# A change to a kernel

A Trainium2 kernel in Tile. Each change is traced through the code before it is run; then its result is given, and at the end why.

## The inputs

From the reference program:

~~~python
D_MODEL = 1024
BATCH = 1
SEQ = 512
DEPTH = 1
DEC_BATCH = 8
DEC_SEQ = 1
PAST_LEN = 2048
PAGE_SIZE = 128
N_HEADS = 16
HEAD_DIM = D_MODEL // N_HEADS
N_KV_HEADS = 4
GROUP = N_HEADS // N_KV_HEADS
KV_W = N_KV_HEADS * HEAD_DIM
D_CONV = D_MODEL
CONV_WIDTH = 31
D_FF = 4 * D_MODEL
CMP_STRIDE = 16
CMP_LEN = 2 * CMP_STRIDE
SLC_BLOCK = 64
SLC_RATIO = SLC_BLOCK // CMP_STRIDE
N_SEL = 16
WINDOW = 512
NSA_Q_BLOCK = 16
EPS = 1e-6
IN_SIZES = (2 * D_CONV, N_HEADS * HEAD_DIM) + (KV_W,) * 6 + (3 * N_HEADS, D_MODEL, D_MODEL)
IN_OFFSETS = tuple(int(v) for v in np.cumsum(IN_SIZES)[:-1])
D_IN = sum(IN_SIZES)
F32 = jnp.float32
kernel_name = "hybrid_conformer_nsa_decode_step"
~~~

The reference program's inputs, by name, type and shape:

~~~text
x_prompt: float32 [1, 512, 1024]
x_sample: float32 [8, 1, 1024]
cache_cmp_kv: float32 [1, 160, 128, 2, 4, 64]
cache_slc_kv: float32 [1, 160, 128, 2, 4, 64]
state_win_kv: float32 [1, 8, 512, 2, 4, 64]
state_conv: float32 [1, 8, 30, 1024]
page_table: int32 [8, 16]
ln1_g: float32 [1, 1024]
w_in: float32 [1, 1024, 6704]
cmp_pos: float32 [1, 32, 2, 64]
cmp_w: float32 [1, 32, 2]
cmp_w1: float32 [1, 2, 64, 64]
cmp_w2: float32 [1, 2, 64, 64]
conv_w: float32 [1, 31, 1024]
conv_b: float32 [1, 1024]
conv_ln_g: float32 [1, 1024]
conv_ln_b: float32 [1, 1024]
w_conv_pw: float32 [1, 1024, 1024]
w_out: float32 [1, 1024, 1024]
ln2_g: float32 [1, 1024]
w_up: float32 [1, 1024, 4096]
w_down: float32 [1, 4096, 1024]
lnf_g: float32 [1024]
~~~

## The kernel

This version passes the check below. Parts that the changes do not touch are left out, as marked.

~~~python
from contextlib import ExitStack, nullcontext
import numpy as np
import concourse.bass as bass
import concourse.tile as tile
from concourse import mybir
from concourse.bass import ds
from concourse._compat import with_exitstack
F32 = mybir.dt.float32
F32R = mybir.dt.float32r
I32 = mybir.dt.int32
AF = mybir.ActivationFunctionType
OP = mybir.AluOpType
AX = mybir.AxisListType
PSUM = bass.MemoryType.PSUM
P = 128
NP_ = 512
NB = 8
T = NP_ + NB
HT = T - 2 * P
HS = (slice(0, 2 * P), slice(2 * P, T))
D = 1024
KD = D // P
NH = 16
NKV = 4
HD = 64
CW = 31
FF = 4096
EPS = 1e-6
FILL = 3000
TL_S = True
KTS_B, SG_B, U1, Y1, UP1 = 4, 6, 2, 2, 2
SC_D = (0, 1)
PS1 = {"pss": 2, "pst": 2, "pso": 1, "psp": 1}
PS2 = {"psx": 4, "psy": 2}
PS3 = {"psd": 4, "pst": 4}
PP_B, DH_B, TQ_B, PT_B, BM_B = 4, 2, 1, 3, 1
SORDER = (8, 9, 0, 1, 2, 3, 4, 5, 6, 7)
LOW2 = lambda nc: nc.vector
CG_B, QK_B, NPB = 4, 1, 2
CONV_D = (0, 1, 2, 3, 4, 5, 6, 7)
CONV_S, W_V2 = (), 20
PT_A = (0, 1)
RT_E = lambda nc: nc.gpsimd
PRI_C, PRI_S, PRI_V, W_V = 2000, 500, 300, 40
GF_E = lambda nc: nc.gpsimd
PARTS = ((0, 4), (4, 7), (7, 8))
PRI_H, PRI_U, CV1 = 200, 0, 8
WR_B, RT_B, VT_B = 3, 5, 1
DUP_E = lambda nc: nc.scalar
PFIRST, MRG = True, True
U_AT, V_AT = 175, 191
U_EARLY = (48, 72, 0, 0)
POOL_P, PROJ_D = True, False
W_P, W_D, W_S, W_D2, W_C, W_U = 50, 70, 130, 12, 64, 12
WIN_E = lambda nc: nc.gpsimd
BIG = 1e30
FLOOR = 1e25
QS = -(HD ** -0.5)
C_U = 0
C_Q = 2048
C_KC, C_VC, C_KS, C_VS, C_KW, C_VW = (3072 + 256 * i for i in range(6))
C_NG = 4608
C_GC = 4656
C_GA = 5680
def shape_constants():
    f = np.float32
    c = {}
    c["ident"] = np.eye(P, dtype=f)
    p = np.arange(P)
    dist = p[:, None] + 384 - np.arange(512)[None, :]
    c["dbase"] = np.where(dist >= 0, dist, BIG).astype(f)
    t = (np.arange(4)[:, None] * P + p[None, :]).T
    dist = t[:, :, None] - (16 * np.arange(32) + 31)[None, None, :]
# ... lines 74 to 89 left out
    c["scb"] = np.tile(scb, (4, 1)).astype(f)
# ... lines 91 to 99 left out
    c["lt"] = np.broadcast_to((n[None, :] < n[:, None]).astype(f), (32, 30, 30)).copy()
    c["iof"] = np.concatenate([(p % 8 * 4)[:, None] + np.arange(4)[None, :], p[:, None] // 8 == np.arange(16)[None, :],
                               (p % 32 * 2)[:, None] + np.arange(2)[None, :], p[:, None] // 32 == np.arange(4)[None, :],
                               (p[:, None, None] // 64 == np.arange(2)[None, :, None]).repeat(16, 2).reshape(P, 32)
# ... lines 104 to 110 left out
def hybrid_layer(ctx: ExitStack, tc: tile.TileContext, I, C, O):
    nc = tc.nc
    (o_yp, o_ys, o_cmp_p, o_cmp_s, o_slc_p, o_slc_s, o_win_p, o_win_s, o_conv_p, o_conv_s) = O
    w_in = I["w_in"][0]
    w_pw = I["w_conv_pw"][0]
    w_out = I["w_out"][0]
    w_up = I["w_up"][0]
    w_down = I["w_down"][0]
    xp = I["x_prompt"][0]
    xs = I["x_sample"].rearrange("b s d -> (b s) d")
    state_win = I["state_win_kv"][0].rearrange("b l j h d -> b l (j h d)")
    state_conv = I["state_conv"][0]
    kv_tok = lambda a: a[0, 0].rearrange("(t p) j h d -> p t j h d", p=P)
    act, dve, pool, pe = nc.scalar, nc.vector, nc.gpsimd, nc.tensor
    def f32(ap):
        return ap.bitcast(F32)
    def area(name, bufs=1, side="left"):
        st = ExitStack()
        return st, st.enter_context(tc.tile_pool(name=name, bufs=bufs, side=side, reuse_waits="tile"))
    consts = ctx.enter_context(tc.tile_pool(name="consts", bufs=1))
# ... lines 131 to 136 left out
    PS = {}
    def phase(key, name, bufs):
        st = ctx.enter_context(ExitStack())
        pool_ = st.enter_context(tc.tile_pool(name=name, bufs=1, space=PSUM, reuse_waits="tile"))
        for tag, n in bufs.items():
            PS[tag] = pool_, n
        PS[key] = st
    def pstile(shape, name, tag):
        pool_, n = PS[tag]
        return pool_.tile(shape, F32, name=name, tag=tag, bufs=n)
    def psd(name="psd"):
        return pstile([P, HT], name, "psd")
    def pss(shape, name="pss"):
        return pstile(shape, name, "pss")
    def pst(shape, name="pst"):
        return pstile(shape, name, "pst")
    def psj(shape, name="psj"):
        return pstile(shape, name, "psd" if PROJ_D else "pst")
    def psp(shape, name="psp"):
        return pstile(shape, name, "psp")
    def pso(shape, name="pso"):
        return pstile(shape, name, "pso")
    def psx(shape, name="psx"):
        return pstile(shape, name, "psx")
    def psy(shape, name="psy"):
        return pstile(shape, name, "psy")
    phase("d", "psd", {"psd": 2})
    phase("x", "ps1", PS1)
    def const(shape, name, dt=F32):
        return consts.tile(shape, dt, name=name)
    def hold(shape, name, dt=F32):
        return keep.tile(shape, dt, name=name)
    ini, init = area("init")
    def once(shape, name, dt=F32):
        return init.tile(shape, dt, name=name)
    def bcast(ap, n):
        return bass.AP(tensor=ap.tensor, offset=ap.offset, ap=[[0, P], [1, n]])
    def newton(r, v, tmp):
        dve.tensor_mul(tmp, r, r)
        dve.tensor_mul(tmp, tmp, v)
        dve.tensor_scalar(tmp, tmp, -0.5, 1.5, op0=OP.mult, op1=OP.add)
        dve.tensor_mul(r, r, tmp)
    xts = []
    for j in range(4):
        xt = once([P, D], f"xt{j}")
        nc.sync.dma_start(xt, xp[P * j:P * j + P])
        xts.append(xt)
    xt = once([P, D], "xt4")
    nc.sync.dma_start(xt[:NB], xs)
    xts.append(xt)
    ident = const([P, P], "ident")
    nc.scalar.dma_start(ident, C["ident"])
    g1b = once([P, D], "g1b")
    nc.scalar.dma_start(g1b, bcast(I["ln1_g"], D))
    sqs = [once([P, D], f"sq{j}") for j in range(2)]
    ones = const([P, P], "ones")
    pool.memset(ones, 1.0 / D)
    pti = once([P, NB, 16], "pti", I32)
    nc.scalar.dma_start(pti.rearrange("p b a -> p (b a)"), bcast(I["page_table"], 16 * NB))
    iof = once([P, 59], "iof")
    nc.scalar.dma_start(iof, C["iof"])
    ptf = once([P, NB], "ptf")
    pta = once([P, NB, 16], "pta")
    gix = const([P, NB, 4], "gix", I32)
    ptc = once([P, NB, 4], "ptc")
    gic = ckp.tile([P, NB, 4, 2], I32, name="gic")
    gib = const([P, 4], "gib", I32)
    pm = once([P, 192], "pm")
    wq = once([P, 2, 8], "wq")
    wqb = once([P, 2], "wqb")
    wpa = ckp.tile([P, 4, 2, 32], F32, name="wpa")
    wpb = ckp.tile([P, 2, P], F32, name="wpb")
    vr = once([40, P], "vr")
    wc = const([P, 32, 2], "wc")
    wp = once([32, 2], "wp")
    pos2 = once([32, 2, 2, HD], "pos2")
    w1bd = ckp.tile([P, 2, P], F32, name="w1bd")
    w2r = once([P, 2, P], "w2r")
    pool.memset(w1bd, 0.0)
    pool.memset(w2r, 0.0)
    w2bd = ckp.tile([P, 2, P], F32, name="w2bd")
    cwr = once([CW, D], "cwr")
    slope = plp.tile([P, NH], F32, name="slope")
    dbase = plp.tile([P, 512], F32, name="dbase")
    dcmp = plp.tile([P, 4, 32], F32, name="dcmp")
    vT = const([P, 40], "vT")
    g2v, cbv, lgv, lbv, g1v = (vT[:, 8 * i:8 * i + 8] for i in range(5))
    half_ln = const([P, 16], "half_ln")
    cwT = const([P, KD, CW], "cwT")
    pev = const([P, 2], "pev")
    def small_loads():
        nc.sync.dma_start(wc, bcast(I["cmp_w"], 64).rearrange("p (w j) -> p w j", j=2))
        nc.sync.dma_start(wp, I["cmp_w"][0])
        nc.sync.dma_start(pm, C["pm"])
        cw_ = I["cmp_w"]
        for s in range(2):
            nc.sync.dma_start(wq[:, s], bass.AP(tensor=cw_.tensor, offset=cw_.offset + 32 * s, ap=[[0, 32], [8, 4], [1, 8]]))
        nc.sync.dma_start(wqb, bass.AP(tensor=cw_.tensor, offset=cw_.offset + 32, ap=[[0, 8], [2, 16], [1, 2]]))
        for r in range(2):
            nc.sync.dma_start(pos2[:, :, r], I["cmp_pos"][0])
        for s in range(2):
            nc.sync.dma_start(w1bd[64 * s:64 * s + 64, :, 64 * s:64 * s + 64], I["cmp_w1"][0].rearrange("j d e -> d j e"))
            nc.sync.dma_start(w2r[64 * s:64 * s + 64, :, 64 * s:64 * s + 64], I["cmp_w2"][0].rearrange("j e f -> e j f"))
        nc.sync.dma_start(slope, C["slope"])
        nc.sync.dma_start(dbase, C["dbase"])
        nc.sync.dma_start(dcmp, C["dcmp"])
        for i, n in enumerate(("ln2_g", "conv_b", "conv_ln_g", "conv_ln_b", "ln1_g")):
            nc.sync.dma_start(vr[8 * i:8 * i + 8], I[n][0].rearrange("(k p) -> k p", p=P))
        nc.sync.dma_start(cwr, I["conv_w"][0])
    def small_prep():
        for i in range(8):
            a = wpa[:, i // 2, i % 2]
            with after(last):
                dve.tensor_scalar(a, pm[:, :32], wq[:, 0, i:i + 1], None, op0=OP.mult)
            dve.scalar_tensor_tensor(a, pm[:, 32:64], wq[:, 1, i:i + 1], a, op0=OP.mult, op1=OP.add)
        for j in range(2):
            with after(last):
                dve.tensor_scalar(wpb[:, j], pm[:, 64:], wqb[:, j:j + 1], None, op0=OP.mult)
        pool.tensor_scalar(w2bd, w2r, 0.5, 1.0, op0=OP.mult, op1=OP.mult)
        ps = pst([P, 2])
        for j in range(2):
            pe.matmul(ps[:, j:j + 1], pos2[:, j].rearrange("p r d -> p (r d)"), wp[:, j:j + 1], start=True, stop=True)
        dve.tensor_copy(pev, ps)
        ps = pst([P, 40])
        pe.transpose(ps, vr, ident[:40, :40])
        act.copy(vT, ps)
        dve.tensor_scalar(half_ln, vT[:, 16:32], 0.5, None, op0=OP.mult)
        ps = pst([P, KD, 32])
        for k in range(KD):
            pe.transpose(ps[:, k, :CW], cwr[:, P * k:P * k + P], ident[:CW, :CW])
        dve.tensor_copy(cwT, ps[:, :, :CW])
    cache_c = I["cache_cmp_kv"][0].rearrange("a (j r) k h d -> (a j) (r k h d)", r=2)
    cache_s = I["cache_slc_kv"][0].rearrange("a (j q r) k h d -> (a j q) (r k h d)", j=8, q=4)
    cache_b = I["cache_cmp_kv"][0].rearrange("a r k h d -> (a r) (k h d)")
    def gather(cache, ix, g):
        pool.indirect_dma_start(out=g.rearrange("p r f -> p (r f)"), out_offset=None, in_=cache,
                                in_offset=bass.IndirectOffsetOnAxis(ap=ix, axis=0))
    rs = once([P, 3, 5], "rs")
    ss = once([P, 5], "ss")
    dve.memset(ss, 1.0)
    act.activation(rs[:, 2], ss, AF.Sqrt)
    def norm1():
        def squares(j):
            n = P if j < 4 else NB
            sq = sqs[int(j == 1)]
            if j == 1:
                dve.scalar_tensor_tensor(sq[:n], xts[j][:n], 1.0, xts[j][:n], op0=OP.mult, op1=OP.mult,
                                         accum_out=ss[:n, j:j + 1])
            else:
                act.activation(sq[:n], xts[j][:n], AF.Square, accum_out=ss[:n, j:j + 1])
        def stats(c):
            dve.tensor_scalar(rs[:, 1, c], ss[:, c], 1.0 / D, EPS, op0=OP.mult, op1=OP.add)
            act.activation(rs[:, 0, c], rs[:, 1, c], AF.Sqrt)
            dve.reciprocal(rs[:, 0, c], rs[:, 0, c])
            newton(rs[:, 0, c], rs[:, 1, c], rs[:, 2, c])
        def scale(j):
            n = P if j < 4 else NB
            dve.scalar_tensor_tensor(xts[j][:n], xts[j][:n], rs[:n, 0, j:j + 1], g1b[:n], op0=OP.mult, op1=OP.mult)
        def turn(j):
            n = P if j < 4 else NB
            for kk in range(2):
                ps = pst([P, 4, P])
                for k in range(4):
                    c = (4 * kk + k) * P
                    pe.transpose(ps[:, k, :n], xts[j][:n, c:c + P], ident[:n, :n])
                oh = hH[:, 4 * kk:4 * kk + 4, P * j:P * j + n]
                act.copy(oh, ps[:, :, :n])
                last = dve.tensor_sub(hL[:, 4 * kk:4 * kk + 4, P * j:P * j + n], ps[:, :, :n], f32(oh))
            return last
        squares(0)
        squares(1)
        stats(slice(0, 2))
        squares(2)
        scale(0)
        scale(1)
        squares(3)
        squares(4)
        turn(0)
        stats(slice(2, 5))
        turn(1)
        scale(2)
        scale(3)
        turn(2)
        scale(4)
        turn(3)
        last = turn(4)
        pt4 = pta.rearrange("p b (i a) -> p (b i) a", a=4)
        dve.tensor_tensor(pt4, pti.rearrange("p b (i a) -> p (b i) a", a=4), iof[:, None, 22:26].to_broadcast([P, 4 * NB, 4]),
                          op=OP.mult)
        dve.tensor_reduce(ptc.rearrange("p b i -> p (b i)"), pt4, axis=AX.X, op=OP.add)
        for rh in range(2):
            dve.tensor_scalar(gic[:, :, :, rh], ptc, 64.0, iof[:, 20 + rh:21 + rh], op0=OP.mult, op1=OP.add)
        pt2 = pta.rearrange("p (t u) a -> p t (u a)", u=2)
        dve.tensor_tensor(pt2, pti.rearrange("p (t u) a -> p t (u a)", u=2), iof[:, None, 26:58].to_broadcast([P, 4, 32]), op=OP.mult)
        dve.tensor_reduce(ptf[:, :4], pt2, axis=AX.X, op=OP.add)
        dve.tensor_scalar(gib, ptf[:, :4], 128.0, iof[:, 58:59], op0=OP.mult, op1=OP.add)
        dve.tensor_tensor(pta, pti, iof[:, None, 4:20].to_broadcast([P, NB, 16]), op=OP.mult)
        dve.tensor_reduce(ptf, pta, axis=AX.X, op=OP.add)
        for b in range(NB):
            dve.scalar_tensor_tensor(gix[:, b], ptf[:, b:b + 1].to_broadcast([P, 4]), 32.0, iof[:, :4], op0=OP.mult, op1=OP.add)
        return last
    hH = hp.tile([P, KD, T], F32R, name="hH", tag="H")
    hL = hp.tile([P, KD, T], F32R, name="hL", tag="L")
    early = {}
    LOW = [pool]
    RAW = [wts, WR_B]
    def wfetch(w, pieces, r0=0):
        raws = []
        for h in range(2):
            raw = RAW[0].tile([P, KD // 2, P], F32, name="wraw", tag="raw", bufs=RAW[1])
            o = 0
            for c, n in pieces:
                r = r0 + D // 2 * h
                nc.sync.dma_start(raw[:, :, o:o + n], w[r:r + D // 2, c:c + n].rearrange("(k p) c -> p k c", p=P))
                o += n
            raws.append(raw)
        return raws
    def wload(w, pieces, r0=0, low=None):
        raws = early.pop(pieces[0][0], None) or wfetch(w, pieces, r0)
        o = sum(n for c, n in pieces)
        wh = wts.tile([P, KD, P], F32R, name="wh")
        wl = wts.tile([P, KD, P], F32R, name="wl")
        for h, raw in enumerate(raws):
            a, b = wh[:, KD // 2 * h:KD // 2 * h + KD // 2, :o], wl[:, KD // 2 * h:KD // 2 * h + KD // 2, :o]
            act.copy(a, raw[:, :, :o])
            (low or LOW[0]).tensor_tensor(b, raw[:, :, :o], f32(a), op=OP.subtract)
        return wh, wl
    def after(ins):
        return tc.issue_after(ins.ins) if ins else nullcontext()
    def dense(wh, wl, aH, aL, evac, n=P, ins=None, halves=(0, 1)):
        for hf in halves:
            c = HS[hf]
            ps = psd()[:, :c.stop - c.start]
            for k in range(KD):
                with after(ins):
                    pe.matmul(ps[:n], wh[:, k, :n], aH[:, k, c], start=(k == 0), stop=False)
                pe.matmul(ps[:n], wh[:, k, :n], aL[:, k, c], start=False, stop=False)
                pe.matmul(ps[:n], wl[:, k, :n], aH[:, k, c], start=False, stop=(k == KD - 1))
            evac(hf, c, ps)
    def pcols(hf):
        return 2 * P * hf, 2 * P
    Qz = hold([P, 2, NB, 32], "Qz")
    pool.memset(Qz, 0.0)
    KX = hold([P, 2, 16], "KX")
    news = hold([P, 2, 256], "news")
    gtok = ckp.tile([P, 4, 48], F32, name="gtok")
# ... lines 383 to 385 left out
    ckD = plp.tile([P, NKV, 2, 32], F32R, name="ckD")
    VcD = plp.tile([32, NKV, HD], F32, name="VcD")
    compK = ckp.tile([P, 2, NB, P], F32, name="compK")
    compV = ckp.tile([P, NB, 256], F32, name="compV")
# ... lines 390 to 392 left out
    def temp(name):
        return temps.tile([P, T], F32, name=name, tag="temp")
    QC, KV, built = {}, {}, set()
    def cmp_kv(ap):
        kvc = attnT[:, 4:]
        kvs = ap.tile([P, 4, NB], F32, name="kvs")
        for f in range(4):
            wh, wl = wload(w_in, [((C_KC, C_VC)[f // 2] + P * (f % 2), P)])
            def ev(hf, c, ps):
                p0, n = pcols(hf)
                act.copy(kvc[:, f, p0:p0 + n], ps[:, :n])
                if hf == 1:
                    dve.tensor_copy(kvs[:, f], ps[:, n:])
            dense(wh, wl, hH, hL, ev)
            yield
        for t in range(5):
            n = P if t < 4 else NB
            ps = psj([P, 4, P])
            for f in range(4):
                pe.transpose(ps[:n, f, :], kvc[:, f, P * t:P * t + P] if t < 4 else kvs[:, f], ident)
            tok = temp("tok")[:, :NP_]
            act.copy(tok[:n], ps[:n].rearrange("p f c -> p (f c)"))
# ... lines 415 to 419 left out
        pa_ = ap.tile([P, 512], F32, name="pf", tag="a")
# ... lines 421 to 436 left out
        for j in range(2):
            pe.matmul(ps[:, j], w1bd[:, j], pf[:, 0, j].rearrange("p h c -> p (h c)"), start=True, stop=True)
        act.activation(hid, ps, AF.Tanh, scale=0.5)
        dve.scalar_tensor_tensor(hid, hid, 1.0, ps, op0=OP.add, op1=OP.mult)
        ps = psj([P, 2, 32])
# ... lines 442 to 453 left out
    def ngates():
        wh, wl = wload(w_in, [(C_NG, 48)])
        ngT = temp("ngT")
        def ev(hf, c, ps):
            act.activation(ngT[:48, c], ps[:48], AF.Tanh, scale=0.5)
        dense(wh, wl, hH, hL, ev, n=48)
        dve.tensor_scalar(ngT[:48], ngT[:48], 0.5, 0.5, op0=OP.mult, op1=OP.add)
        ps = psj([P, 4, 48])
        for t in range(4):
            pe.transpose(ps[:, t], ngT[:48, P * t:P * t + P], ident[:48, :48])
        act.copy(gtok, ps)
        for r in range(3):
# ... lines 466 to 471 left out
    def project(g):
# ... lines 473 to 478 left out
        for t in range(2):
            wh, wl = wload(w_in, [(C_Q + 256 * g + P * t, P)])
            def ev(hf, c, ps):
                act.activation(qc[:, t, c], ps, AF.Copy, scale=QS)
                if hf == 1:
                    for s in range(2):
                        act.copy(Qz[64 * s_:64 * s_ + 64, half, :, 4 * g + 2 * t + s], qc[64 * s:64 * s + 64, t, NP_:])
            dense(wh, wl, hH, hL, ev)
            yield
        for j in range(2):
            wh, wl = wload(w_in, [((C_KS, C_VS)[j] + 64 * g, 64), ((C_KW, C_VW)[j] + 64 * g, 64)])
            if j == 1:
                kt = temp("kt")
# ... lines 492 to 497 left out
            for t in range(4):
                pe.transpose(ps[:, t], kt[:, P * t:P * t + P], ident)
            tok = vtok if j == 1 else temp("tok")[:, :NP_].rearrange("p (t r d) -> p t r d", t=4, r=2)
            act.copy(tok.rearrange("p t r d -> p t (r d)"), ps)
            for r, o in enumerate((o_slc_p, o_win_p)):
                nc.sync.dma_start(kv_tok(o)[:, :, j, g], tok[:, :, r])
            ps = psj([NB, P])
            pe.transpose(ps, kt[:, NP_:], ident)
            for r in range(2):
                dve.tensor_copy(news[32 * j:32 * j + NB, r, 64 * g:64 * g + 64], ps[:, 64 * r:64 * r + 64])
# ... lines 508 to 510 left out
    RT, HP, HV = {}, [], []
    def build_q(g, pr, ap):
        qc = QC[g]
        t = RT[g, "q", pr] = ap.tile([P, 2, NP_], F32R, name="rt", bufs=RT_B)
        for e in range(2):
            a, o = 64 * e, 64 - 64 * e
            act.copy(t[a:a + 64, e], qc[a:a + 64, pr, :NP_])
            RT_E(nc).tensor_tensor(t[o:o + 64, e], qc[a:a + 64, pr, :NP_], f32(t[a:a + 64, e]), op=OP.subtract)
        if pr == 1:
            built.add(g)
    def build_k(g, r, ap):
        kv = KV[g]
        t = RT[g, "k", r] = ap.tile([P, 2, NP_], F32R, name="rt", bufs=RT_B)
        a, o = 64 * r, 64 - 64 * r
        act.copy(t[a:a + 64, 0], kv[a:a + 64, 0, :NP_])
        dve.tensor_sub(t[a:a + 64, 1], kv[a:a + 64, 0, :NP_], f32(t[a:a + 64, 0]))
        DUP_E(nc).dma_start(f32(t[o:o + 64]), f32(t[a:a + 64]))
    def build_v(g, ap):
        vt = RT[g, "v"] = ap.tile([P, 4, 2, HD], F32, name="vt", bufs=VT_B)
        act.copy(vt, KV[g][:, 1, :NP_].rearrange("p (t r d) -> p t r d", t=4, r=2))
    def attend(g, ap):
# ... lines 532 to 543 left out
        for pr in range(2):
            hs = (2 * pr, 2 * pr + 1)
            dhs, dcs = [], []
            for hh in hs:
                h = 4 * g + hh
                dh = ap.tile([P, 512], F32, name="dh", bufs=DH_B)
                dc = ap.tile([P, 4, 32], F32, name="dc", bufs=2)
                pool.tensor_scalar(dh, dbase, slope[:, h:h + 1], 1.0, op0=OP.mult, op1=OP.mult)
                pool.tensor_scalar(dc, dcmp, slope[:, h:h + 1], 1.0, op0=OP.mult, op1=OP.mult)
                dhs.append(dh)
                dcs.append(dc)
            po = pso([P, 512])
            rq, vt = RT[g, "q", pr], RT[g, "v"]
            for r in (0, 1, -1):
# ... lines 558 to 560 left out
                st = ap.tile([P, 3, 2, 4], F32, name="st", bufs=3)
                for e, hh in enumerate(hs):
                    if r < 0:
                        pc = ap.tile([P, 4, 32], F32, name="pc", bufs=2)
                        psc = pss([P, 4, 32])
                        phs.append([pc[:, i] for i in range(4)])
                    else:
                        pp = ap.tile([P, 1280], F32, name="pp", bufs=PP_B)
                        phs.append([pp[:, 64 * i * (i + 1):64 * (i + 1) * (i + 2)] for i in range(4)])
                    for i in range(4):
                        nk = P * (i + 1)
# ... lines 572 to 575 left out
                        for l in range(2):
                            k = ckD[:, g, l] if r < 0 else RT[g, "k", r][:, l, :nk]
                            hpe = pe.matmul(ps, q, k, start=(l == 0), stop=(l == 1))
                        HP.append(hpe)
                        bias = dcs[e][:, i] if r < 0 else dhs[e][:, 384 - P * i:512]
                        ph = phs[e][i]
                        HV.append(dve.tensor_tensor_reduce(out=ph, in0=ps, in1=bias, scale=1.0, scalar=FLOOR, op0=OP.add,
                                                           op1=OP.min, accum_out=st[:, 0, e, i:i + 1]))
                        act.activation(ph, ph, AF.Exp, scale=-1.0, bias=st[:, 0, e, i:i + 1], accum_out=st[:, 1, e, i:i + 1])
                        if r >= 0:
                            yield
# ... lines 587 to 599 left out
                c = 16 * (r + 1) + 4 * g + 2 * pr
                for es in ((slice(0, 2),) if MRG else (slice(0, 1), slice(1, 2))):
                    dve.tensor_scalar(sm[:, es], sm[:, es], 1e-30, None, op0=OP.max)
                    dve.reciprocal(rr[:, es], sm[:, es])
# ... lines 604 to 611 left out
                for js in ((0,), (1,), (2, 3)) if r >= 0 else ((0,),):
                    n = P if r >= 0 else 32
                    pts = []
                    for e in range(2):
                        ps = pst([P, 512])
                        off, o = {}, 0
                        for j in js:
                            off[j] = o
                            for i in range(j, 4):
                                pe.transpose(ps[:n, o:o + P], phs[e][i][:, P * j:P * j + n], ident)
                                o += P
                        pt = ap.tile([P, 512], F32, name="pt", bufs=PT_B)
                        (act.copy if e in PT_A else dve.tensor_copy)(pt[:n, :o], ps[:n, :o])
                        pts.append(pt)
                    for j in js:
                        v = vt[:, j, r] if r >= 0 else VcD[:, g]
# ... lines 628 to 633 left out
    def pool_cache(pp):
        ps_ = psp if POOL_P else pst
        for b in range(NB):
            po = psp([P, 2, 256])
            if b % 2 == 0:
                bd = pp.tile([P, 1, 512], F32, name="bd")
                gather(cache_b, gib[:, b // 2:b // 2 + 1], bd)
            for rh in range(2):
                gs = []
                for i in range(4):
                    g = pp.tile([P, 2, 512], F32, name="cg", bufs=CG_B)
                    gather(cache_c, gic[:, b, i, rh:rh + 1], g)
                    gs.append(g)
                for r in range(2):
                    for j in range(2):
# ... lines 649 to 651 left out
                yield
            h = slice(64 * (b % 2), 64 * (b % 2) + 64)
            for j in range(2):
                pe.matmul(po[:, j], wpb[h, j], bd[h, 0, 256 * j:256 * j + 256], start=False, stop=True, skip_group_check=True)
            acc = pp.tile([P, 512], F32, name="acc", tag="a")
            act.copy(acc, po.rearrange("p j f -> p (j f)"))
            ps = ps_([P, 4, P])
            for f in range(4):
                pe.transpose(ps[:, f], acc[:, P * f:P * f + P], ident)
            pl = pp.tile([P, 2, 256], F32, name="pl", tag="a")
            for j in range(2):
                act.activation(pl[:, j], ps[:, 2 * j:2 * j + 2].rearrange("p f c -> p (f c)"), AF.Identity, bias=pev[:, j:j + 1])
            yield
            for j in range(2):
                ps = ps_([P, 256])
                pe.matmul(ps, w1bd[:, j], pl[:, j], start=True, stop=True)
                hid = pp.tile([P, 256], F32, name="hidc", bufs=1)
                act.activation(hid, ps, AF.Tanh, scale=0.5)
                dve.scalar_tensor_tensor(hid, hid, 1.0, ps, op0=OP.add, op1=OP.mult)
                ps = ps_([P, 2, P])
# ... lines 672 to 679 left out
    def sample_cmp(bp, msk, oC):
        bt = lambda shape, name: bp.tile(shape, F32, name=name)
# ... lines 682 to 697 left out
        for u in range(2):
            dve.tensor_tensor_reduce(out=pc[:, u], in0=ps[:, u], in1=scb, scale=1.0, scalar=FLOOR, op0=OP.add, op1=OP.min,
                                     accum_out=sv[:, u, 0:1])
            act.activation(pc[:, u], pc[:, u], AF.Exp, scale=-1.0, bias=sv[:, u, 0:1], accum_out=sv[:, u, 1:2])
# ... lines 702 to 744 left out
    class Sample:
        def __init__(self, sp, gp, msk, oC):
            self.sp, self.gp, self.msk, self.oC = sp, gp, msk, oC
            t = lambda sh, n, p=sp: p.tile(sh, F32, name=n)
            self.acc = t([P, NB + 2, 256], "sacc")
            self.st = t([P, 2, NB + 2], "sst")
            self.sn = t([32, 2, NB], "snew")
            for n, sh, p in (("sb_slc", [P, 4, P], gp), ("sb_win", [P, 4, P], gp), ("sel", [P, 32], sp), ("selw", [P, 4, 32], sp)):
                setattr(self, n, p.tile(sh, F32, name=n, tag="bm", bufs=BM_B) if n == "sb_win" else t(sh, n, p))
                nc.sync.dma_start(getattr(self, n), C[n])
        def first(self):
            ps = psx([32, NB, 2])
            for b in range(NB):
                for h in range(2):
                    pe.matmul(ps[:, b], Qz[:, h, b], KX[:, h, b:b + 9:8], start=(h == 0), stop=(h == 1))
            dve.tensor_copy(self.sn.rearrange("p s b -> p b s"), ps)
            yield
        def cached(self, b, q):
            g = self.gp.tile([P, 4, 512], F32, name="sg", bufs=SG_B)
            gather(cache_s, gix[:, b, q:q + 1], g)
            return g
        def window(self, b):
            g = self.gp.tile([P, 4, 512], F32, name="sg", bufs=SG_B)
            WIN_E(nc).dma_start(g, state_win[b].rearrange("(p r) f -> p r f", r=4))
            return g
        def attend(self, col):
            sp, st = self.gp, self.st
            if col < NB:
                bias = sp.tile([P, 4, P], F32, name="bm", tag="bm", bufs=BM_B)
# ... lines 774 to 778 left out
            for e in range(4 // NPB):
# ... lines 780 to 784 left out
                for i in range(NPB * e, NPB * e + NPB):
                    b = col if col < NB else 4 * (col - NB) + i
                    kt = [sp.tile([P, 512], F32, name="kts", tag="kts", bufs=KTS_B) for h in range(2)]
                    g = self.cached(b, i) if col < NB else self.window(b)
                    gs.append(g)
                    for h in range(2):
                        ps = psx([P, 4, P])
                        for r in range(4):
                            pe.transpose(ps[:, r], g[:, r, P * h:P * h + P], ident)
                        act.copy(kt[h], ps.rearrange("p r k -> p (r k)"))
                    for h in range(2):
                        pe.matmul(pq[32 * i:32 * i + 32], Qz[:, h, b], kt[h], start=(h == 0), stop=(h == 1))
                    yield
                t = sp.tile([P, 512], F32, name="tq", tag="tq", bufs=TQ_B)[lo:hi]
                dve.tensor_tensor_reduce(out=t, in0=pq[lo:hi], in1=bias[lo:hi].rearrange("p r k -> p (r k)"), scale=1.0,
                                         scalar=FLOOR, op0=OP.add, op1=OP.min, accum_out=st[lo:hi, 0, col:col + 1])
                act.activation(t, t, AF.Exp, scale=-1.0, bias=st[lo:hi, 0, col:col + 1], accum_out=st[lo:hi, 1, col:col + 1])
                ps = psx([P, 4, w])
                for r in range(4):
                    pe.transpose(ps[:, r], t[:, P * r:P * r + P], ident[lo:hi, lo:hi])
                pt = sp.tile([P, 4, w], F32, name="spt", bufs=TQ_B)
                act.copy(pt, ps)
# ... lines 807 to 815 left out
        def finish(self):
            st, sn = self.st, self.sn
            t = lambda sh, n: self.sp.tile(sh, F32, name=n)
# ... lines 819 to 848 left out
            gt = lambda name, tag, bufs: self.gp.tile([P, 512], F32, name=name, tag=tag, bufs=bufs)
# ... lines 850 to 858 left out
            for s in range(2):
                pe.transpose(ps[:, s], xn[:, s], ident[:32, :32])
            dve.tensor_copy(wn[32:32 + NB], ps)
            for s in range(2):
                dve.tensor_tensor(rN[32:32 + NB, s], wn[32:32 + NB, s, None, :].to_broadcast([NB, NB, 32]),
                                  ident[32:32 + NB, 32:32 + NB, None].to_broadcast([NB, NB, 32]), op=OP.mult)
            yield
            po = psy([P, 2, 256])
            ni = slice(32, 32 + NB)
            for n in range(4):
                for b in range(NB):
# ... lines 870 to 876 left out
            for u in range(2):
                ps = psx([HD, NKV, 4, 32])
                for g in range(NKV):
                    pe.transpose(ps[:, g].rearrange("p i m -> p (i m)"), oc[:, u, HD * g:HD * g + HD], ident)
                for g in range(NKV):
                    for par in range(2):
# ... lines 883 to 885 left out
    U, Y = {}, {}
    cdone = []
    def utile():
        return uy1.tile([P, 552], F32, name="u", bufs=U1)
    def ytile(k):
        p, n = (uy1, Y1) if k < Y1 else (UY["p"], KD - Y1)
        return p.tile([P, T], F32, name="y", bufs=n)
    def u_proj():
        for k in range(KD):
# ... lines 895 to 900 left out
            ah = temp("ah")
            wh, wl = wload(w_in, [(C_U + P * k, P)])
            dense(wh, wl, hH, hL, lambda hf, c, ps: act.activation(ah[:, c], ps, AF.Copy, scale=0.5), ins=ins)
            wh, wl = wload(w_in, [(C_U + D + P * k, P)])
            tb = temp("tb")
            u = utile()
            pool.memset(u[:, :30], 0.0)
            def ev(hf, c, ps):
                act.activation(tb[:, c], ps, AF.Tanh, scale=0.5)
                dve.scalar_tensor_tensor(u[:, 30 + c.start:30 + c.stop], tb[:, c], 1.0, ah[:, c], op0=OP.add,
                                         op1=OP.mult)
# ... lines 912 to 916 left out
    def chan_sum():
        while "acc" in UY and pend:
            acc = UY["acc"][:, :NP_]
            if "sum" in UY:
                dve.tensor_add(acc, acc, pend.pop()[:, :NP_])
            elif len(pend) > 1:
                dve.tensor_add(acc, pend.pop()[:, :NP_], pend.pop()[:, :NP_])
                UY["sum"] = True
            else:
                return
    def conv_taps(ks, share):
        prev = None
        for k in ks:
# ... lines 930 to 936 left out
            if share:
                act.activation(yk, u[:, 0:NP_], AF.Identity, scale=cwT[:, k, 0:1], bias=cbv[:, k:k + 1])
            else:
                with after(HV[V_AT] if k == max(UP1, ks[0]) and V_AT else prev):
                    dve.tensor_scalar(yk, u[:, 0:NP_], cwT[:, k, 0:1], cbv[:, k:k + 1], op0=OP.mult, op1=OP.add)
            for w in range(1, CW):
                if share:
                    tm = temp("ctm")[:, :NP_]
                    act.activation(tm, u[:, w:w + NP_], AF.Copy, scale=cwT[:, k, w:w + 1])
                    pool.tensor_tensor(yk, yk, tm, op=OP.add)
                else:
                    prev = dve.scalar_tensor_tensor(yk, u[:, w:w + NP_], cwT[:, k, w:w + 1], yk, op0=OP.mult, op1=OP.add)
                if w % 4 == 0:
                    yield
            cdone.append(k)
            pend.append(y)
            chan_sum()
    def conv_state(pp):
        for a in range(2):
            sr = pp.tile([P, 2, 512], F32, name="sr", tag="cg", bufs=CG_B).rearrange("p a c -> p (a c)")[:120]
            last = nc.sync.dma_start(sr, state_conv[4 * a:4 * a + 4].rearrange("b w c -> (b w) c"))
            for kk in range(2):
                ps = (psp if POOL_P else pst)([P, 4, 4, 30])
                for k in range(4):
                    c = P * (4 * kk + k)
                    pe.transpose(ps[:, k].rearrange("p b w -> p (b w)"), sr[:, c:c + P], ident[:120, :120])
                tm = pp.tile([P, 512], F32, name="tm", tag="a")[:, :480].rearrange("p (k b w) -> p k b w", k=4, b=4)
                w = cwT[:, 4 * kk:4 * kk + 4, None, 0:30].to_broadcast([P, 4, 4, 30])
# ... lines 965 to 970 left out
    def conv_sample():
# ... lines 972 to 976 left out
        for kk in range(2):
            ps = psx([38, 4, P])
            for k in range(4):
                pe.transpose(ps[:, k], uT30[:, 4 * kk + k], ident)
            ct = temp("ct")[:38, :512]
            act.copy(ct, ps.rearrange("p k c -> p (k c)"))
# ... lines 983 to 985 left out
    def colmean(src, eps, out, psum_tile, acc):
        prev = src(0)
        for k in range(1, KD):
            dve.tensor_add(acc, prev, src(k))
            prev = acc
        for hf in range(2):
            ps = psum_tile([P, HT])[:, :HS[hf].stop - HS[hf].start]
            pe.matmul(ps, ones, acc[:, HS[hf]], start=True, stop=True)
            dve.tensor_scalar(out[:, HS[hf]], ps, eps, None, op0=OP.add)
    def square(src, t):
        act.activation(t, src, AF.Square)
        return t
    def conv_norm():
# ... lines 999 to 1008 left out
        for k in range(KD):
            z = Y[k][:, :T]
            dve.tensor_sub(z, z, mean)
            sq = square(z, temp("ysq"))
            if prev is not None:
                dve.tensor_add(acc, prev, sq)
                sq = acc
            prev = sq
            if k % 2:
                yield
# ... lines 1019 to 1025 left out
        dve.tensor_scalar(v5[:NB, 0, 4:], ps[:NB, 4:5], EPS, None, op0=OP.add)
        act.activation(v5[:, 1], v5[:, 0], AF.Sqrt)
        dve.reciprocal(v5[:, 1], v5[:, 1])
        newton(v5[:, 1], v5[:, 0], v5[:, 2])
        dg = acc[:, :512].rearrange("p (j t) -> p j t", j=4)
        for j in range(4):
            dve.tensor_scalar(dg[:, j], ident, v5[:, 1, j:j + 1], float(D), op0=OP.mult, op1=OP.mult)
        dve.tensor_scalar(acc[:, 512:], ident[:, :NB], v5[:, 1, 4:5], float(D), op0=OP.mult, op1=OP.mult)
        for hf in range(2):
            ps = psd()[:, :HS[hf].stop - HS[hf].start]
# ... lines 1036 to 1039 left out
    def conv_act(cH, cL):
        for k in range(KD):
            z = Y[k][:, :T]
            dve.tensor_mul(z, z, UY["rstd"])
            th, v = temp("th"), temp("v")
            act.activation(th, z, AF.Tanh, scale=half_ln[:, k:k + 1], bias=half_ln[:, 8 + k:9 + k])
            act.activation(v, z, AF.Identity, scale=half_ln[:, k:k + 1], bias=half_ln[:, 8 + k:9 + k])
            dve.scalar_tensor_tensor(v, th, 1.0, v, op0=OP.add, op1=OP.mult)
            act.copy(cH[:, k], v)
            dve.tensor_sub(cL[:, k], v, f32(cH[:, k]))
            yield
    def gate_attn():
        for k in range(KD):
            wh, wl = wload(w_in, [(C_GA + P * k, P)])
            ga = temp("ga")
            def ev(hf, c, ps):
                act.activation(ga[:, c], ps, AF.Tanh, scale=0.5)
                p0, n = pcols(hf)
                a = attnT[:, k, p0:p0 + n]
                dve.scalar_tensor_tensor(a, ga[:, p0:p0 + n], 1.0, a, op0=OP.add, op1=OP.mult)
            dense(wh, wl, hH, hL, ev)
            dve.tensor_scalar(sA[:, k], ga[:, NP_:], 1.0, None, op0=OP.add)
            yield
    def gate_conv():
        for k in range(KD):
            wh, wl = wload(w_in, [(C_GC + P * k, P)])
            gc = GC[k] = gcp.tile([P, T], F32, name="gc", bufs=KD)
            dense(wh, wl, hH, hL, lambda hf, c, ps: act.activation(gc[:, c], ps, AF.Tanh, scale=0.5))
            yield
    def merge(cH, cL, mH, mL):
        for k in range(KD):
            gc = GC[k]
            wh, wl = wload(w_pw, [(P * k, P)])
            def ev(hf, c, ps):
                g = gc[:, c]
                dve.scalar_tensor_tensor(g, g, 1.0, ps, op0=OP.add, op1=OP.mult)
                dve.tensor_add(g, attnT[:, k, c], g)
                act.activation(mH[:, k, c], g, AF.Copy, scale=0.5)
                dve.scalar_tensor_tensor(mL[:, k, c], g, 0.5, f32(mH[:, k, c]), op0=OP.mult, op1=OP.subtract)
            dense(wh, wl, cH, cL, ev)
            yield
    def run(*gens, until=None):
        gens = [e if len(e) == 3 else [e[0], e[1], 0.0] for e in gens]
        while gens and (until is None or any(e[0] is until for e in gens)):
            e = min(gens, key=lambda e: (e[2] + 0.5) / e[1])
            try:
                next(e[0])
                e[2] += 1
            except StopIteration:
                gens.remove(e)
        return [(e[0], e[1]) for e in gens]
    def seq(*gens):
        for g in gens:
            yield from g
    def urgent(g, n):
        while True:
            h = tc.high_priority(offset=n) if n else nullcontext()
            with h:
                try:
                    next(g)
                except StopIteration:
                    return
            yield
    def alternate(a, n, b, m):
        live = [(a, n), (b, m)]
        while live:
            for e in list(live):
                for _ in range(e[1]):
                    try:
                        next(e[0])
                    except StopIteration:
                        live.remove(e)
                        break
                    yield
    class low_priority:
        def __enter__(self):
            self.g = tc.high_priority(offset=-FILL)
            self.g.__enter__()
        def __exit__(self, *a):
            self.g.__exit__(*a)
    def filler(g):
        while True:
            with low_priority():
                try:
                    next(g)
                except StopIteration:
                    return
            yield
    for c in (C_Q, C_Q + P) if PFIRST else (C_KC, C_KC + P):
        early[c] = wfetch(w_in, [(c, P)])
    with tc.manual_schedule():
        last = norm1()
    small_loads()
    small_prep()
    ini.close()
    def after_start(g):
        while True:
            with tc.issue_after(last.ins):
                try:
                    next(g)
                except StopIteration:
                    return
            yield
    qk_s, qkp = area("qkp")
    def qk(name):
        return qkp.tile([P, 4, T], F32, name=name, tag="qk", bufs=QK_B)
    pa, ap = area("ap")
    uy1_s, uy1 = area("uy1", side="right")
    msk, oC = uy1.tile([P, NB, 32], F32, name="msk"), uy1.tile([P, 2, 256], F32, name="oC")
    pl2_s, plp2 = area("plp2", side="right")
    UY = {}
    def project_all():
        if PFIRST:
            yield from project(0)
            yield from ngates()
        yield from cmp_kv(plp2)
        if not PFIRST:
            yield from ngates()
            yield from project(0)
        for g in range(1, NKV):
            yield from project(g)
# ... lines 1161 to 1174 left out
    def lowered(g, n):
        while True:
            with tc.high_priority(offset=-n):
                try:
                    next(g)
                except StopIteration:
                    return
            yield
# ... lines 1183 to 1199 left out
    S = Sample(sp, sgp, msk, oC)
    sA = sp.tile([P, KD, NB], F32, name="sA")
    GC, cs2 = {}, []
    def sample_stage():
        yield from urgent(S.first(), PRI_C)
        for col in SORDER:
            yield from urgent(S.attend(col), PRI_S)
    def conv_post():
        UY["acc"] = UY["p"].tile([P, T], F32, name="cacc")
        UY["v5"] = UY["p"].tile([P, 3, 5], F32, name="v5")
# ... lines 1210 to 1218 left out
        cs2.extend(hp.tile([P, KD, T], F32R, name=n, tag=n[1]) for n in ("cH", "cL"))
        yield from conv_act(*cs2)
    def gates():
        yield from gate_attn()
        yield from gate_conv()
# ... lines 1224 to 1231 left out
    x1 = x1p.tile([P, KD, T], F32, name="x1")
# ... lines 1233 to 1238 left out
    mH = m2.tile([P, KD, T], F32R, name="mH")
    mL = m2.tile([P, KD, T], F32R, name="mL")
    gs, gp = area("gp", side="right")
    def residual():
        for j in range(5):
            n = P if j < 4 else NB
            xt = gp.tile([P, D], F32, name="xr", tag="p4", bufs=2)
            nc.sync.dma_start(xt[:n], xp[P * j:P * j + P] if j < 4 else xs)
            for kk in range(2):
                ps = pst([P, 4, P])
                for k in range(4):
                    c = (4 * kk + k) * P
                    pe.transpose(ps[:, k, :n], xt[:n, c:c + P], ident[:n, :n])
                act.copy(x1[:, 4 * kk:4 * kk + 4, P * j:P * j + n], ps[:, :, :n])
            yield
# ... lines 1254 to 1258 left out
    xgH = hp.tile([P, KD, T], F32R, name="xgH", tag="H")
    xgL = hp.tile([P, KD, T], F32R, name="xgL", tag="L")
    for k in range(KD):
        wh, wl = wload(w_out, [(P * k, P)])
        def ev(hf, c, ps):
            dve.tensor_add(x1[:, k, c], x1[:, k, c], ps)
        dense(wh, wl, mH, mL, ev)
        act.activation(xgH[:, k], x1[:, k], AF.Copy, scale=g2v[:, k:k + 1])
        dve.scalar_tensor_tensor(xgL[:, k], x1[:, k], g2v[:, k:k + 1], f32(xgH[:, k]), op0=OP.mult, op1=OP.subtract)
    ms, xacc = temp("ms"), temp("xacc")
# ... lines 1269 to 1272 left out
    y8 = ep.tile([NB, D], F32, name="y8")
    gfb = ep.tile([P, D], F32, name="gfb")
    nc.sync.dma_start(gfb, bass.AP(tensor=I["lnf_g"].tensor, offset=I["lnf_g"].offset, ap=[[0, P], [1, D]]))
    fv = ep.tile([P, 3, 5], F32, name="fv")
    dve.memset(fv, 1.0)
    act.activation(fv[:, 2], fv[:, 1], AF.Sqrt)
    fe = ep.tile([P, 2, 5], F32, name="fe")
    dve.memset(fe, 1.0)
# ... lines 1281 to 1291 left out
    def up(hc):
        a = aT[hc] = apool.tile([P, 2, 4, T], F32R, name="aT", bufs=3)
        for k in range(4):
            wh, wl = wload(w_up, [(512 * hc + P * k, P)], low=dve)
            def ev(hf, c, ps):
                rl = temp("rl")[:, c]
                act.activation(rl, ps, AF.Relu)
                act.activation(a[:, 0, k, c], rl, AF.Square)
                dve.tensor_mul(rl, rl, rl)
                dve.tensor_sub(a[:, 1, k, c], rl, f32(a[:, 0, k, c]))
            dense(wh, wl, xgH, xgL, ev)
# ... lines 1303 to 1305 left out
            def __init__(self, l):
                self.l = l
            def __getitem__(self, ix):
                p, k, c = ix
                return (a0, a1)[k // 4][p, self.l, k % 4, c]
        for hs, k in [((0, 1), k) for k in range(KD)] if q < 3 else [((hf,), k) for hf in range(2) for k in range(KD)]:
            wh, wl = wload(w_down, [(P * k, P)], r0=D * q, low=dve)
            def ev(hf, c, ps):
                dve.tensor_add(x1[:, k, c], x1[:, k, c], ps)
# ... lines 1315 to 1320 left out
    def tokens(hf, k):
        js = range(2 * hf, 2 * hf + 2)
        ps = pst([P, 2, P])
        for j in js:
            pe.transpose(ps[:, j - 2 * hf], x1[:, k, P * j:P * j + P], ident)
        act.copy(yt[:, 2 * hf:2 * hf + 2, P * k:P * k + P], ps)
        p = next(i for i, (a, b) in enumerate(PARTS) if a <= k < b)
        a, b = PARTS[p]
        if hf == 1:
            if k == a:
                held[p] = pst([NB, 4, P])
            pe.transpose(held[p][:, k - a], x1[:, k, NP_:], ident)
        if k < b - 1:
            return
        c = slice(P * a, P * b)
        if hf == 1:
            act.copy(y8[:, c], held[p][:, :b - a].rearrange("p k c -> p (k c)"))
        for j in range(2 * hf, 2 * hf + 2 + hf):
            y, n = (yt[:, j, c], P) if j < 4 else (y8[:, c], NB)
            if j % 2:
                dve.scalar_tensor_tensor(temp("sqd")[:n, :P * (b - a)], y, 1.0, y, op0=OP.mult, op1=OP.mult,
                                         accum_out=fv[:n, p, j:j + 1])
            else:
                act.activation(temp("sqa")[:n, :P * (b - a)], y, AF.Square, accum_out=fv[:n, p, j:j + 1])
            if p < 2:
                GF_E(nc).tensor_tensor(y, y, gfb[:n, c], op=OP.mult)
    def final(hf):
        js = slice(2 * hf, 2 * hf + 2 + hf)
        f0, f1, f2 = (fv[:, i, js] for i in range(3))
        c = slice(P * PARTS[2][0], D)
        dve.tensor_add(f0, f0, f1)
        dve.tensor_add(f0, f0, f2)
        dve.scalar_tensor_tensor(f1, f0, 1.0 / D, fe[:, 1, js], op0=OP.mult, op1=OP.add)
        act.activation(f0, f1, AF.Sqrt)
        dve.reciprocal(f0, f0)
        newton(f0, f1, f2)
        for j in range(js.start, js.stop):
            y, n = (yt[:, j], P) if j < 4 else (y8, NB)
            r = fv[:n, 0, j:j + 1]
            if j % 2:
                act.activation(y[:, :c.start], y[:, :c.start], AF.Copy, scale=r)
            else:
                dve.tensor_scalar(y[:, :c.start], y[:, :c.start], r, None, op0=OP.mult)
# ... lines 1364 to 1376 left out
_INS = ["x_prompt", "x_sample", "cache_cmp_kv", "cache_slc_kv", "state_win_kv", "state_conv", "page_table", "ln1_g", "w_in",
        "cmp_pos", "cmp_w", "cmp_w1", "cmp_w2", "conv_w", "conv_b", "conv_ln_g", "conv_ln_b", "w_conv_pw", "w_out",
        "ln2_g", "w_up", "w_down", "lnf_g"]
_OUTS = [(1, 512, 1024), (8, 1, 1024), (1, 1, 512, 2, 4, 64), (1, 8, 1, 2, 4, 64), (1, 1, 512, 2, 4, 64),
         (1, 8, 1, 2, 4, 64), (1, 1, 512, 2, 4, 64), (1, 8, 512, 2, 4, 64), (1, 1, 30, 1024), (1, 8, 30, 1024)]
def kernel(**inputs):
# ... lines 1383 to 1385 left out
    arrays, I, C, O = {}, {}, {}, []
    for name in _INS:
        a = np.ascontiguousarray(inputs[name])
        arrays[f"in_{name}_dram"] = a
        I[name] = nc.dram_tensor(f"in_{name}_dram", a.shape, mybir.dt.from_np(a.dtype), kind="ExternalInput").ap()
    for name, a in shape_constants().items():
        arrays[f"c_{name}_dram"] = a
        C[name] = nc.dram_tensor(f"c_{name}_dram", a.shape, F32, kind="ExternalInput").ap()
    for i, shape in enumerate(_OUTS):
        O.append(nc.dram_tensor(f"out_{i}_dram", shape, F32, kind="ExternalOutput").ap())
# ... lines 1396 to 1400 left out
~~~

## The check

Each version is built for the chip and then run in the instruction-level simulator with its race detector on. The run must end, and the outputs must be finite and agree with the reference within bounds. A version can fail by a data race, a semaphore race, a deadlock, NaN or inf, wrong values, a read of memory that it has not written, or a refusal by the build. The simulator fills memory that was never written with NaN and refuses most reads of bytes that still belong to an earlier tile. Tile gives a tile its slot at its first write; tiles of one tag take their slots in the order in which the code first writes them, while other ready work may be reordered; a deadlock over slots is found when the kernel is built.

## Change 1, to the kernel above

~~~diff
--- before.py
+++ after.py
@@ -43,7 +43,7 @@
 RT_E = lambda nc: nc.gpsimd
 PRI_C, PRI_S, PRI_V, W_V = 2000, 500, 300, 40
 GF_E = lambda nc: nc.gpsimd
-PARTS = ((0, 4), (4, 7), (7, 8))
+PARTS = ((0, 4), (4, 6), (6, 8))
 PRI_H, PRI_U, CV1 = 200, 0, 8
 WR_B, RT_B, VT_B = 3, 5, 1
 DUP_E = lambda nc: nc.scalar
@@ -176,25 +176,24 @@
         dve.tensor_mul(tmp, tmp, v)
         dve.tensor_scalar(tmp, tmp, -0.5, 1.5, op0=OP.mult, op1=OP.add)
         dve.tensor_mul(r, r, tmp)
-    xts = []
-    for j in range(4):
-        xt = once([P, D], f"xt{j}")
-        nc.sync.dma_start(xt, xp[P * j:P * j + P])
-        xts.append(xt)
-    xt = once([P, D], "xt4")
-    nc.sync.dma_start(xt[:NB], xs)
-    xts.append(xt)
+    rs = once([P, 3, 5], "rs")
+    ss = once([P, 5], "ss")
+    dve.memset(ss, 1.0)
+    act.activation(rs[:, 2], ss, AF.Sqrt)
+    xts = [once([P, D], f"xt{j}") for j in range(5)]
+    g1b = once([P, D], "g1b")
     ident = const([P, P], "ident")
-    nc.scalar.dma_start(ident, C["ident"])
-    g1b = once([P, D], "g1b")
-    nc.scalar.dma_start(g1b, bcast(I["ln1_g"], D))
+    def xload(j):
+        nc.sync.dma_start(xts[j] if j < 4 else xts[j][:NB], xp[P * j:P * j + P] if j < 4 else xs)
+    xload(0)
+    nc.sync.dma_start(g1b, bcast(I["ln1_g"], D))
+    xload(1)
+    nc.sync.dma_start(ident, C["ident"])
     sqs = [once([P, D], f"sq{j}") for j in range(2)]
     ones = const([P, P], "ones")
     pool.memset(ones, 1.0 / D)
     pti = once([P, NB, 16], "pti", I32)
-    nc.scalar.dma_start(pti.rearrange("p b a -> p (b a)"), bcast(I["page_table"], 16 * NB))
     iof = once([P, 59], "iof")
-    nc.scalar.dma_start(iof, C["iof"])
     ptf = once([P, NB], "ptf")
     pta = once([P, NB, 16], "pta")
     gix = const([P, NB, 4], "gix", I32)
@@ -271,19 +270,10 @@
     def gather(cache, ix, g):
         pool.indirect_dma_start(out=g.rearrange("p r f -> p (r f)"), out_offset=None, in_=cache,
                                 in_offset=bass.IndirectOffsetOnAxis(ap=ix, axis=0))
-    rs = once([P, 3, 5], "rs")
-    ss = once([P, 5], "ss")
-    dve.memset(ss, 1.0)
-    act.activation(rs[:, 2], ss, AF.Sqrt)
     def norm1():
         def squares(j):
             n = P if j < 4 else NB
-            sq = sqs[int(j == 1)]
-            if j == 1:
-                dve.scalar_tensor_tensor(sq[:n], xts[j][:n], 1.0, xts[j][:n], op0=OP.mult, op1=OP.mult,
-                                         accum_out=ss[:n, j:j + 1])
-            else:
-                act.activation(sq[:n], xts[j][:n], AF.Square, accum_out=ss[:n, j:j + 1])
+            act.activation(sqs[j % 2][:n], xts[j][:n], AF.Square, accum_out=ss[:n, j:j + 1])
         def stats(c):
             dve.tensor_scalar(rs[:, 1, c], ss[:, c], 1.0 / D, EPS, op0=OP.mult, op1=OP.add)
             act.activation(rs[:, 0, c], rs[:, 1, c], AF.Sqrt)
@@ -304,16 +294,17 @@
                 last = dve.tensor_sub(hL[:, 4 * kk:4 * kk + 4, P * j:P * j + n], ps[:, :, :n], f32(oh))
             return last
         squares(0)
+        stats(slice(0, 1))
         squares(1)
-        stats(slice(0, 2))
+        scale(0)
+        stats(slice(1, 2))
+        scale(1)
+        turn(0)
         squares(2)
-        scale(0)
-        scale(1)
+        turn(1)
         squares(3)
         squares(4)
-        turn(0)
         stats(slice(2, 5))
-        turn(1)
         scale(2)
         scale(3)
         turn(2)
@@ -1125,8 +1116,12 @@
                 except StopIteration:
                     return
             yield
-    for c in (C_Q, C_Q + P) if PFIRST else (C_KC, C_KC + P):
-        early[c] = wfetch(w_in, [(c, P)])
+    early[C_Q] = wfetch(w_in, [(C_Q, P)])
+    for j in range(2, 5):
+        xload(j)
+    early[C_Q + P] = wfetch(w_in, [(C_Q + P, P)])
+    nc.sync.dma_start(pti.rearrange("p b a -> p (b a)"), bcast(I["page_table"], 16 * NB))
+    nc.sync.dma_start(iof, C["iof"])
     with tc.manual_schedule():
         last = norm1()
     small_loads()
~~~

### Trace

1. The diff, in its order.
 - `PARTS` becomes ((0,4),(4,6),(6,8)). It touches `held[p]` (PSUM tag `pst`), `fv[:, p, j]`, the `sqd`/`sqa` temps, and column slices of `yt`, `y8` and `gfb`.
 - `rs`, `ss`, their memset and the first Sqrt move up. The five `xt` tiles and `g1b` are named first. `xload(j)` replaces the loop. `g1b` and `ident` move from the scalar queue to sync. The `pti` and `iof` loads leave this place.
 - The old `rs`/`ss` block goes. `squares` always runs on ScalarE with `sqs[j % 2]`.
 - `norm1` gets a new order, with `stats` over 0:1, 1:2 and 2:5.
 - The early weight fetch is written out, with `xload(2..4)` between the two fetches and the `pti` and `iof` loads after them.

2. `PARTS`, the index. `p = next(i for i, (a, b) in enumerate(PARTS) if a <= k < b)` gives k=0..3 -> 0, k=4,5 -> 1, k=6,7 -> 2. All eight k are covered once. Early return applies at k < b-1, so k=3, 5 and 7 do the work on columns 0:512, 512:768 and 768:1024. `held[p] = pst([NB, 4, P])` has room for k-a = 0..3, and the parts use at most 4. Its copy reads `[:, :b - a]`: for p=2 that is entries 0 and 1, written at k=6 and k=7. No unwritten entry is read.

3. Do the `pst` slots suffice for `held[2]`, which now spans two trips? `PS3` gives `pst` 4 slots. The order of first writes at the end is ps(k=6), held[2], ps(k=7). The longest span is still part 0: ps0, held[0], ps1, ps2, ps3, where held[0] is the second of five and only ps0 need be free for ps3. ps0 ends with its `act.copy`, which depends on nothing later. Part 2 is shorter than that.

4. `PARTS`, the gain and scale. For p < 2, GpSimd multiplies `y` by `gfb[:n, c]`, now columns 0:768, in SBUF. `final` sets `c = slice(P * PARTS[2][0], D)` = 768:1024 and scales `y[:, :c.start]` = 0:768 by `r`. So the boundary follows the constant. The sums of squares f0+f1+f2 come from 4+2+2 = 8 blocks = 1024 columns, taken before each gain multiply. The square temps are at most 512 wide inside T = 520. The treatment of 768:1024 is in left-out lines of `final`; the printed `c` is derived from `PARTS`, and nothing printed fixes the old 896.

5. Names and writers at the start. `once`, `const`, `newton` and `bcast` are defined before the new block. `rs[:, 2]` is written over all five columns from `ss` = 1.0, hence 1.0. The writers of `xts`: j=0,1 at the top, j=2,3,4 through `xload` after the first `wfetch`, all traced before `norm1()`. For j=4 the target is `xts[4][:NB]` with `xs`, as every reader uses n = NB = 8. `g1b` and `ident` have their loads before the first `scale` and `turn`. `pti` and `iof` are loaded in the lines just before the manual block, and their only printed readers are at the end of `norm1`. Plain loads are legal from sync.

6. `norm1` by hand. squares(0) writes `ss[:, 0]`; stats(0:1) reads it and fills rs 0 and rs 1 of column 0; squares(1); scale(0) uses `rs[:, 0, 0]`; stats(1:2); scale(1); turn(0). Then squares(2) and turn(1), squares(3), squares(4), stats(2:5), scale(2), scale(3), turn(2), scale(4), turn(3), turn(4). Every j is squared before it is scaled and scaled before it is turned. `squares` reads the unscaled `xts[j]` in each case. Rows 8.. of `ss[:, 4]` keep 1.0 from the memset, so the statistics stay finite. The one-column slices `[P, 1]` are ordinary operands. `sqs[0]` takes j=0,2,4 and `sqs[1]` takes j=1,3, write-only scratch on one engine; the rewrites are tracked as accesses of the same tile.

7. Could fixed order in the block lock the engines? ScalarE has squares(0), Sqrt, squares(1), Sqrt, turn(0) copies; the second Sqrt waits on VectorE's `tensor_scalar` on `ss[:, 1]`, which follows scale(0), which waits on the first Sqrt. Each wait points backwards in the written order. In `turn`, two `pst` slots serve two tiles each, freed by a copy and a subtraction that come right after the transposes. No cycle.

8. The raw slots. `WR_B` = 3, and the two early fetches write four `raw` tiles. The fourth needs raw 0 back, released by the `act.copy` and the GpSimd subtraction in `wload` of project(0), traced after `norm1`. `pti` and `iof` are now written after that fourth fetch. Does the tail of `norm1` wait on a load stuck behind it on sync?
 - Both loads go to `bufs=1` init tiles with no former owner and depend on nothing, so they are ready work that may be placed ahead of the fetch lacking a slot.
 - Even if sync held them back, raw 0's release needs only its own load, ScalarE and GpSimd. ScalarE's part of the block ends with turn(4), before any read of `pti`. The `pti` readers are VectorE instructions, and `issue_after(last.ins)` adds edges only on VectorE. So raw 0 can still be freed.
 - xload(2..4) precede the fourth fetch and are not caught.
 The early fetch already crossed the block in the passing version with the same four tiles against three slots, and `small_loads`, read by `small_prep`, already stood behind it. What is new is only a reader inside the manual block, and the two items above answer it unless the block holds back all later work.

9. Keys of `early`: C_Q and C_Q + P, the same as with `PFIRST` True; `wload` pops them by `pieces[0][0]` = C_Q + 0 and C_Q + 128 for g=0. The removed loop variable `c` has no printed outer reader, since the nested functions bind their own.

10. Precision. Column 1's square sum moves from VectorE to ScalarE Square, as the other columns already had; Sqrt is followed by a reciprocal and a Newton step as before. The three-way split of the last norm regroups fp32 sums. Space: no tile is added or enlarged.

11. Weighing. No fault follows from the printed lines. The riskiest new access is the read of `pti` and `iof` inside the manual block after loads written behind the fourth raw fetch; it closes on the bufs=1 tiles being ready at once and on `act.copy(a, raw[:, :, :o])` needing nothing from those reads. A build deadlock there is the leading remaining risk, then an unseen width in `final`. The forecast is a pass.

Verdict before the run: it passes the check (chance of passing: 86 in 100).

### Result

The version passed the check.

## Why change 1 passed

A near version read memory that it had not written, or went out of bounds:

~~~text
RuntimeError: Attempt to read data for sbuf tensor pti_104 (id: 18) accessed memory that's uninitialized
~~~

From that version to this one:

~~~diff
--- before.py
+++ after.py
@@ -225,6 +225,4 @@
     pev = const([P, 2], "pev")
     def small_loads():
-        nc.sync.dma_start(pti.rearrange("p b a -> p (b a)"), bcast(I["page_table"], 16 * NB))
-        nc.sync.dma_start(iof, C["iof"])
         nc.sync.dma_start(wc, bcast(I["cmp_w"], 64).rearrange("p (w j) -> p w j", j=2))
         nc.sync.dma_start(wp, I["cmp_w"][0])
@@ -1123,4 +1121,6 @@
         xload(j)
     early[C_Q + P] = wfetch(w_in, [(C_Q + P, P)])
+    nc.sync.dma_start(pti.rearrange("p b a -> p (b a)"), bcast(I["page_table"], 16 * NB))
+    nc.sync.dma_start(iof, C["iof"])
     with tc.manual_schedule():
         last = norm1()
~~~

The change removes the early scalar-queue loads of `pti` and `iof`, so each needs a new writer traced ahead of its readers. Those readers sit inside `norm1()`: after `last = turn(4)`, `dve.tensor_tensor(pt4, pti.rearrange(...), iof[:, None, 22:26]...)` starts the page-index arithmetic.

The passing version puts `nc.sync.dma_start(pti.rearrange("p b a -> p (b a)"), ...)` and `nc.sync.dma_start(iof, C["iof"])` just above `with tc.manual_schedule(): last = norm1()`. Dependencies are tracked from the accesses as they are traced, so the VectorE reads wait on these loads.

The near version held the same two loads in `small_loads()`, which is called after `norm1()`. The reads were then traced with no earlier writer, and a later write cannot feed them. Its message, a read of `pti_104` that is "uninitialized", names the first such operand. `iof` was in the same position, but the message does not name it.

The deciding rule is that a tile's writer must be traced before its reader. The code's call order and the message show it. The kernel before the change met it by loading both tiles where they were named.

Four `raw` tiles against `WR_B` = 3 did not stop the build. A simulator pass leaves behaviour on a chip not run.

The trace in hindsight. The forecast was right. Step 5 decided it: it listed the new writer of each moved tile and found the `pti` and `iof` loads "in the lines just before the manual block", ahead of their readers at the end of `norm1`. The result settles the doubt of steps 8 and 11: a sync load written behind the fourth `raw` tile does not deadlock the build with a reader in the manual block. The run does not show which of step 8's two reasons holds, and the first depends on how the scheduler places ready work. Step 4 rested partly on left-out lines of `final`, beyond the printed `c`; the pass agrees with its reading of the 768 boundary.

To carry over. When a change moves loads into or out of helper functions, compare where each helper is called with where the first reader is called. Here a load in `small_loads()` came after the reads in `norm1()`, even though `small_loads` is defined above it.
